# A change to a kernel

A Trainium2 kernel in Tile for eight cores. Each change is traced through the code before it is run; then its result is given, and at the end why.

## The inputs

From the reference program:

~~~python
D_MODEL = 1024
BATCH = 1
SEQ = 4096
DEPTH = 1
MIX_WIDTH = D_MODEL
CONV_WIDTH = MIX_WIDTH // 2
ATTN_HEADS = 8
HEAD_DIM = (MIX_WIDTH - CONV_WIDTH) // ATTN_HEADS
ATTN_WIDTH = ATTN_HEADS * HEAD_DIM
CONV_K = 3
DILATED_CONFIGS = ((128, 1), (512, 4), (2048, 16))
Q_BLOCK = 128
NUM_BUCKETS = 32
MAX_DISTANCE = 1024
EPS = 1e-6
NEG = -1e30
kernel_name = "hybrid_shortconv_dilated_attn_block"
_drawn_inputs = setup_float32
def setup_float32(seed: int = 0) -> dict:
    key = jax.random.key(0)
    ks = jax.random.split(key, 9)
    proj_cols = 4 * CONV_WIDTH + 4 * ATTN_WIDTH
    x = jax.random.normal(ks[0], (BATCH, SEQ, D_MODEL), jnp.float32)
    norm_w = 1.0 + 0.05 * jax.random.normal(ks[1], (D_MODEL,), jnp.float32)
    w_in = jax.random.normal(ks[2], (D_MODEL, proj_cols), jnp.float32) * D_MODEL ** -0.5
    conv_w = jax.random.normal(ks[3], (CONV_K, CONV_WIDTH), jnp.float32) * CONV_K ** -0.5
    conv_b = 0.01 * jax.random.normal(ks[4], (CONV_WIDTH,), jnp.float32)
    q_norm_w = 1.0 + 0.05 * jax.random.normal(ks[5], (HEAD_DIM,), jnp.float32)
    k_norm_w = 1.0 + 0.05 * jax.random.normal(ks[6], (HEAD_DIM,), jnp.float32)
    rel_bias = 0.5 * jax.random.normal(ks[7], (NUM_BUCKETS, ATTN_HEADS), jnp.float32)
    w_out = jax.random.normal(ks[8], (MIX_WIDTH, D_MODEL), jnp.float32) * MIX_WIDTH ** -0.5
    return {"x": x, "norm_w": norm_w, "w_in": w_in, "conv_w": conv_w, "conv_b": conv_b,
            "q_norm_w": q_norm_w, "k_norm_w": k_norm_w, "rel_bias": rel_bias, "w_out": w_out}
def setup_float32(seed=0):
    import zlib
    import numpy as np
    out = dict(_drawn_inputs(seed))
    spreads = {}
    factors = {'conv_b': 8.0, 'q_norm_w': 8.0, 'k_norm_w': 8.0, 'rel_bias': 3.227}
    for name, (base, spread) in spreads.items():
        noise = np.random.default_rng([zlib.crc32(name.encode()), seed]).standard_normal(out[name].shape)
        drawn = base * np.exp(spread * noise) if base else spread * noise
        out[name] = __import__('jax').numpy.asarray(drawn.astype(out[name].dtype))
    for name, factor in factors.items():
        out[name] = (out[name] * factor).astype(out[name].dtype)
    return out
def setup_inputs():
    return {k: jnp.asarray(v).astype(jnp.bfloat16) for k, v in setup_float32(0).items()}
~~~

## The kernel

This version passes the check below.

~~~python
import contextlib
import math
import numpy as np
import concourse.bass as bass
from concourse import mybir
F32 = mybir.dt.float32
F16 = mybir.dt.float16
BF16 = mybir.dt.bfloat16
ACT = mybir.ActivationFunctionType
ALU = mybir.AluOpType
ALL = [list(range(8))]
NEG = -1e30
EPS = 1e-6
DIL = (1, 4, 16)
def input_shard_spec():
    return {}
def _bucket(rel):
    n = np.abs(rel)
    nf = np.maximum(n, 1).astype(np.float32)
    large = 8 + (np.log(nf / np.float32(8)) / np.float32(math.log(128.0)) * np.float32(8)).astype(np.int32)
    large = np.minimum(large, 15)
    return np.where(rel > 0, 16, 0) + np.where(n < 8, n, large)
def _consts():
    onehot = np.zeros((33, 3, 512), np.float32)
    for g, d in enumerate(DIL):
        for i in range(512):
            rel = i - 255
            if abs(rel) <= 64:
                onehot[int(_bucket(np.array(rel * d))), g, i] = 1.0
            else:
                onehot[32, g, i] = NEG
    p = np.arange(128)
    sel = np.zeros((128, 40, 128), np.float32)
    s = 0
    for d in (4, 16):
        w = 128 // d
        for r in range(d):
            sel[:, s, :] = (p[None, :] % d == r) & (p[None, :] // d == p[:, None] % w)
            s += 1
    for d in (4, 16):
        w = 128 // d
        for t in range(d):
            sel[:, s, :] = (p[None, :] // w == t) & (p[None, :] % w == p[:, None] // d)
            s += 1
    msk = np.zeros((128, 40), np.float32)
    msk[:, 0:4] = p[:, None] // 32 == np.arange(4)[None]
    msk[:, 4:20] = p[:, None] // 8 == np.arange(16)[None]
    msk[:, 20:24] = p[:, None] % 4 == np.arange(4)[None]
    msk[:, 24:40] = p[:, None] % 16 == np.arange(16)[None]
    blk = np.kron(np.eye(2), np.ones((64, 64))) / 64.0
    return onehot, sel, msk, blk
def kernel(tc, ins, outs):
    nc = tc.nc
    import ml_dtypes
    from concourse.libnrt import PhysicalAddress, get_dma_mask_from_physical, logical_to_physical_core_id
    bf = ml_dtypes.bfloat16
    xf = ins["x"].rearrange("b s d -> (b s) d")
    outf = outs[0].rearrange("b s d -> (b s) d")
    onehot_np, sel_np, msk_np, blk_np = _consts()
    hm_np = np.ones((8, 8, 1), np.float32)
    hm_np[0, 0] = 0.0
    hm_np[7, 7] = 0.0
    blob_np = np.concatenate([np.eye(128), blk_np, msk_np], axis=1)
    c_blob = nc.inline_tensor(blob_np.astype(bf), name="c_blob")
    c_onehot = nc.inline_tensor(onehot_np.astype(bf).reshape(33, 1536), name="c_onehot")
    c_sel = nc.inline_tensor(sel_np.astype(bf).reshape(128, 40 * 128), name="c_sel")
    c_hm = nc.inline_tensor(hm_np, name="c_hm")
    bline = nc.dram_tensor("bline", [3, 128 * 512 + 512], BF16)
    vdram = nc.dram_tensor("vdram", [4096, 64], F16)
    KB = 1024
    ET = mybir.EngineType
    pid = nc.partition_id()
    first = pid == 0
    nc.scalar.preload_act_table_set("natural_log_exp_and_others")
    with (
        tc.sbuf_pool(name="const", bufs=1) as cp,
        tc.sbuf_pool(name="ovl", bufs=1) as op,
        tc.sbuf_pool(name="work", bufs=2) as wp,
        tc.psum_pool(name="ps", bufs=4) as pp,
        contextlib.ExitStack() as stack,
    ):
        stack.enter_context(tc.manual_schedule(engines={ET.PE, ET.Activation, ET.DVE, ET.Pool}))
        nwB = cp.tile([128, 1024], BF16, name="nwB")
        nc.scalar.dma_start(out=nwB[:], in_=ins["norm_w"].rearrange("(o c) -> o c", o=1).to_broadcast((128, 1024)))
        xs = cp.tile([128, 4, 1024], BF16, name="xs")
        for j in range(4):
            nc.sync.dma_start(out=xs[:, j, :], in_=xf[bass.ds(pid * 128 + 1024 * j, 128), :])
        zero = cp.tile([128, 512], BF16, name="zero")
        nc.vector.memset(zero[:], 0.0)
        epsb = cp.tile([128, 1], F32, name="epsb")
        nc.vector.memset(epsb[:], EPS)
        blob = cp.tile([128, 296], BF16, name="blob")
        nc.scalar.dma_start(out=blob[:], in_=c_blob[:, :])
        blk, msk = blob[:, 128:256], blob[:, 256:296]
        rb = cp.tile([33, 1], BF16, name="rb")
        nc.vector.memset(rb[:], 1.0)
        nc.gpsimd.dma_start(out=rb[0:32, :], in_=ins["rel_bias"][:, bass.ds(pid, 1)], allow_slow_non_contiguous=True)
        small = cp.tile([128, 2], BF16, name="small")
        nc.gpsimd.dma_start(out=small[0:64, 0:1], in_=ins["q_norm_w"].rearrange("(c o) -> c o", o=1))
        nc.gpsimd.dma_start(out=small[64:128, 0:1], in_=ins["k_norm_w"].rearrange("(c o) -> c o", o=1))
        onehot = cp.tile([33, 3, 512], BF16, name="onehot")
        nc.gpsimd.dma_start(out=onehot[:], in_=c_onehot.rearrange("k (g w) -> k g w", g=3))
        ident = cp.tile([128, 128], F16, name="ident")
        nc.vector.tensor_copy(out=ident[:], in_=blob[:, 0:128])
        wsrc = ins["w_in"].rearrange("(k p) c -> p k c", p=128)
        wsec = {}
        def load_sec(name, sec, off):
            wsec[name] = op.tile([128, 8, 512], BF16, name="w" + name, offset=off)
            nc.sync.dma_start(out=wsec[name][:], in_=wsrc[:, :, 512 * sec : 512 * sec + 512])
        load_sec("v", 6, 16 * KB)
        wqk = op.tile([128, 8, 2, 512], BF16, name="wqk", offset=0)
        for hh in range(2):
            for s in range(2):
                c0 = 2048 + 512 * s + 256 * hh
                nc.sync.dma_start(out=wqk[:, :, s, 256 * hh : 256 * hh + 256], in_=wsrc[:, :, c0 : c0 + 256])
        xh = cp.tile([8, 1024], BF16, name="xh")
        nc.sync.dma_start(out=xh[0:1, :], in_=xf[bass.ds((pid * 128 + 4095) & 4095, 1), :])
        nc.sync.dma_start(out=xh[1:4, :], in_=xf[1023 : 1023 + 3072, :].rearrange("(j r) d -> j r d", j=3)[:, bass.ds(pid * 128, 1), :])
        nc.sync.dma_start(out=xh[4:7, :], in_=xf[128 : 128 + 3072, :].rearrange("(j r) d -> j r d", j=3)[:, bass.ds(pid * 128, 1), :])
        nc.sync.dma_start(out=xh[7:8, :], in_=xf[bass.ds((pid * 128 + 3200) & 4095, 1), :])
        hm = cp.tile([8, 1], F32, name="hm")
        nc.sync.dma_start(out=hm[:], in_=c_hm[bass.ds(pid, 1), :, :].rearrange("o r c -> (o r) c"))
        cwr = cp.tile([16, 128], BF16, name="cwr")
        nc.sync.dma_start(out=cwr[0:12, :], in_=ins["conv_w"].rearrange("t (b c) -> (t b) c", c=128))
        nc.sync.dma_start(out=cwr[12:16, :], in_=ins["conv_b"].rearrange("(b c) -> b c", c=128))
        load_sec("za", 7, 24 * KB)
        load_sec("zc", 3, 32 * KB)
        load_sec("gb", 1, 40 * KB)
        load_sec("u", 0, 48 * KB)
        load_sec("gc", 2, 56 * KB)
        sel = cp.tile([128, 40, 128], BF16, name="sel")
        nc.sync.dma_start(out=sel[:], in_=c_sel.rearrange("p (s q) -> p s q", s=40))
        woc = cp.tile([128, 4, 1024], BF16, name="woc")
        nc.sync.dma_start(out=woc[:], in_=ins["w_out"][0:512, :].rearrange("(b p) n -> p b n", p=128))
        warm = pp.tile([128, 512], F32, name="O", bufs=2)
        def dummies(n):
            for i in range(n):
                nc.tensor.matmul(warm[:], zero[:, 0:128], zero[:], start=True, stop=True, skip_group_check=True)
        dummies(14)
        hT = op.tile([128, 8, 4, 128], F16, name="hT", offset=96 * KB)
        hTh = cp.tile([128, 8, 8], F16, name="hTh")
        vs = op.tile([128, 8, 4, 64], F16, name="vs", offset=72 * KB)
        def norm_scale(src, n):
            ss = wp.tile([128, 1], F32, name="ss", bufs=4)
            junk = wp.tile([128, 1024], BF16, name="junk", bufs=1)
            nc.scalar.activation(out=junk[0:n, :], in_=src, func=ACT.Square, accum_out=ss[0:n, :])
            lg = wp.tile([128, 1], F32, name="lg", bufs=4)
            nc.scalar.activation(out=lg[0:n, :], in_=ss[0:n, :], func=ACT.Ln, scale=1.0 / 1024, bias=epsb[0:n, :])
            rs = wp.tile([128, 1], F32, name="rs", bufs=4)
            nc.scalar.activation(out=rs[0:n, :], in_=lg[0:n, :], func=ACT.Exp, scale=-0.5)
            return rs
        def norm_mul(src, rs, n):
            hn = wp.tile([128, 1024], F16, name="hn", bufs=2)
            nc.vector.scalar_tensor_tensor(out=hn[0:n, :], in0=src, scalar=rs[0:n, :], in1=nwB[0:n, :], op0=ALU.mult, op1=ALU.mult)
            return hn
        def v_proj(j):
            ps = pp.tile([128, 512], F32, name="mm", bufs=2)
            for k in range(8):
                nc.tensor.matmul(ps[:], hT[:, k, j, :], wsec["v"][:, k, :], start=(k == 0), stop=(k == 7))
            nc.scalar.copy(out=vs[:, :, j, :], in_=ps[:].rearrange("p (h e) -> p h e", h=8))
        rss = [norm_scale(xs[:, j, :], 128) for j in range(4)]
        for j in range(4):
            hn = norm_mul(xs[:, j, :], rss[j], 128)
            pt = pp.tile([128, 8, 128], F16, name="s")
            for k in range(8):
                nc.tensor.transpose(pt[:, k, :], hn[:, 128 * k : 128 * k + 128], ident[:])
            if j % 2:
                nc.scalar.copy(out=hT[:, :, j, :], in_=pt[:])
            else:
                nc.vector.tensor_copy(out=hT[:, :, j, :], in_=pt[:])
            if j:
                v_proj(j - 1)
            else:
                dummies(4)
        nrm = cp.tile([128, 1], F32, name="nrm")
        nc.vector.tensor_copy(out=nrm[:], in_=small[:, 0:1])
        nc.vector.tensor_scalar(out=nrm[0:64, :], in0=nrm[0:64, :], scalar1=0.125, scalar2=None, op0=ALU.mult)
        v_proj(3)
        with tc.collective(replica_groups=ALL, shared_outs=[vdram[:, :]], sems=1, stream="v") as cc:
            inc = cc.remote_dma_broadcast_einops(
                vdram.rearrange("(j r t) e -> t r j e", j=4, r=8), vs[:], remote_sem=cc.sems[0], rearrange="R t S j e -> S t R j e")
            cc.wait_inc(cc.sems[0], inc, acquire=[vdram[:, :]])
        qks = op.tile([128, 4, 8, 128], F16, name="qks", offset=64 * KB)
        lhsb = cp.tile([33, 128], BF16, name="lhsb")
        bl = cp.tile([128, 3, 512], BF16, name="bl")
        tab = cp.tile([128, 3, 384], BF16, name="tab")
        cw = cp.tile([128, 16], F32, name="cw")
        def qk_proj(h):
            ps = pp.tile([128, 512], F32, name="mm", bufs=2) if h % 2 else pp.tile([128, 512], F32, name="s")
            for k in range(8):
                for s in range(2):
                    nc.tensor.matmul(ps[64 * s : 64 * s + 64, :], wqk[:, k, s, 64 * h : 64 * h + 64], hT[:, k, :, :],
                                     start=(k == 0), stop=(k == 7))
            sq = wp.tile([128, 512], BF16, name="sq")
            nc.scalar.activation(out=sq[:], in_=ps[:], func=ACT.Square)
            return ps, sq
        def qk_norm(h, ps, sq):
            pn = pp.tile([128, 512], F32, name="O", bufs=2)
            nc.tensor.matmul(pn[:], blk, sq[:], start=True, stop=True)
            lg = wp.tile([128, 512], F32, name="f5", bufs=4)
            nc.scalar.activation(out=lg[:], in_=pn[:], func=ACT.Ln, bias=epsb[:])
            rs = wp.tile([128, 512], F32, name="f5", bufs=4)
            nc.scalar.activation(out=rs[:], in_=lg[:], func=ACT.Exp, scale=-0.5)
            nc.vector.scalar_tensor_tensor(out=qks[:, :, h, :], in0=ps[:].rearrange("p (j t) -> p j t", j=4), scalar=nrm[:],
                                           in1=rs[:].rearrange("p (j t) -> p j t", j=4),
                                           op0=ALU.mult, op1=ALU.mult)
        def bias_line(g):
            if g == 0:
                nc.vector.tensor_copy(out=lhsb[:], in_=rb[:].to_broadcast((33, 128)))
            pb = pp.tile([128, 512], F32, name="s")
            nc.tensor.matmul(pb[:], lhsb[:], onehot[:, g, :], start=True, stop=True)
            nc.vector.tensor_copy(out=bl[:, g, :], in_=pb[:])
        prev = None
        for h in range(8):
            cur = qk_proj(h)
            if prev:
                qk_norm(h - 1, *prev)
            prev = cur
            if h < 3:
                bias_line(h)
            elif h == 3:
                nc.scalar.dma_start(out=bline[:, 0 : 128 * 512].rearrange("g (q w) -> q g w", w=512), in_=bl[:])
                rsh = norm_scale(xh[:], 8)
                nc.vector.tensor_tensor(out=rsh[0:8, :], in0=rsh[0:8, :], in1=hm[:], op=ALU.mult)
                hnh = norm_mul(xh[:], rsh, 8)
            elif h == 5:
                pt = pp.tile([128, 8, 8], F16, name="s")
                for k in range(8):
                    nc.tensor.transpose(pt[:, k, :], hnh[0:8, 128 * k : 128 * k + 128], ident[0:8, 0:8])
                nc.vector.tensor_copy(out=hTh[:], in_=pt[:])
            elif h == 6:
                nc.scalar.dma_start(out=tab[:], in_=bline[:, 127 : 127 + 128 * 511].rearrange("g (q w) -> q g w", w=511)[:, :, 0:384])
                pw = pp.tile([128, 16], F32, name="s")
                nc.tensor.matmul(pw[:], cwr[:], ident[0:16, 0:16], start=True, stop=True)
                nc.vector.tensor_scalar(out=cw[:], in0=pw[:], scalar1=0.5, scalar2=None, op0=ALU.mult)
        NT = {0: 32, 1: 8, 2: 2}
        def tiles_of(half):
            return {
                0: [(0, 0, 16 * half + t) for t in range(16)],
                1: [(1, r, 4 * half + t) for r in range(4) for t in range(4)],
                2: [(2, r, half) for r in range(16)],
            }
        def start_of(g, pi):
            return min(max(2 * pi - 1, 0), 2 * NT[g] - 4)
        asil = cp.tile([128, 4, 4, 128], BF16, name="asil")
        pc = cp.tile([128, 4, 4, 130], BF16, name="pc")
        yc = cp.tile([128, 4, 512], BF16, name="yc")
        v4s = "p (j t) -> p j t"
        def silu2(ps, out):
            th = wp.tile([128, 512], F32, name="f5", bufs=4)
            nc.scalar.activation(out=th[:], in_=ps[:], func=ACT.Tanh, scale=0.5)
            nc.vector.scalar_tensor_tensor(out=out, in0=th[:], scalar=1.0, in1=ps[:], op0=ALU.add, op1=ALU.mult)
        us = {}
        def post(name, cb, ps):
            if name == "za":
                silu2(ps, asil[:, cb, :, :].rearrange("p j t -> p (j t)"))
            elif name == "zc":
                silu2(ps, yc[:, cb, :])
            elif name == "gb":
                nc.vector.tensor_tensor(out=yc[:, cb, :], in0=ps[:], in1=yc[:, cb, :], op=ALU.mult)
            elif name == "u":
                us[cb] = wp.tile([128, 512], F32, name="f5", bufs=4)
                nc.vector.tensor_copy(out=us[cb][:], in_=ps[:])
            else:
                nc.vector.tensor_tensor(out=pc[:, cb, :, 1:129], in0=ps[:].rearrange(v4s, j=4), in1=us[cb][:].rearrange(v4s, j=4), op=ALU.mult)
                t = wp.tile([128, 4, 128], F32, name="cv")
                nc.gpsimd.tensor_scalar(out=t[:], in0=pc[:, cb, :, 1:129], scalar1=cw[:, 4 + cb : 5 + cb], scalar2=cw[:, 12 + cb : 13 + cb],
                                        op0=ALU.mult, op1=ALU.add)
                for off, tap in ((0, 0), (2, 8)):
                    t2 = wp.tile([128, 4, 128], F32, name="cv2", bufs=1)
                    nc.gpsimd.tensor_scalar(out=t2[:], in0=pc[:, cb, :, off : off + 128], scalar1=cw[:, tap + cb : tap + cb + 1], scalar2=1.0,
                                            op0=ALU.mult, op1=ALU.mult)
                    nc.gpsimd.tensor_tensor(out=t[:], in0=t[:], in1=t2[:], op=ALU.add)
                nc.gpsimd.tensor_tensor(out=yc[:, cb, :].rearrange(v4s, j=4), in0=t[:], in1=yc[:, cb, :].rearrange(v4s, j=4), op=ALU.mult)
        def projections(items):
            late = None
            for name, cb in items:
                if name == "halo":
                    ph = pp.tile([128, 2, 4, 2, 4], F32, name="O", bufs=2)
                    for s, nm_ in enumerate(("u", "gc")):
                        for c in range(4):
                            for k in range(8):
                                nc.tensor.matmul(ph[:, s, c, :, :], wsec[nm_][:, k, 128 * c : 128 * c + 128], hTh[:, k, :],
                                                 start=(k == 0), stop=(k == 7))
                            if late:
                                post(*late)
                                late = None
                            yield
                    uh = wp.tile([128, 4, 2, 4], F32, name="uh", bufs=1)
                    nc.vector.tensor_copy(out=uh[:], in_=ph[:, 0])
                    nc.vector.tensor_tensor(out=pc[:, :, :, 0:130:129].rearrange("p b j s -> p b s j"), in0=ph[:, 1], in1=uh[:], op=ALU.mult)
                    continue
                ps = pp.tile([128, 512], F32, name="mm", bufs=2)
                for k in range(8):
                    nc.tensor.matmul(ps[:], wsec[name][:, k, 128 * cb : 128 * cb + 128], hT[:, k, :, :], start=(k == 0), stop=(k == 7))
                    if k == 4 and late:
                        post(*late)
                    if k < 7:
                        yield
                late = (name, cb, ps)
                yield
            if late:
                for _ in range(3):
                    yield
                post(*late)
        zap = projections([("za", m) for m in range(4)])
        for _ in range(5):
            next(zap)
        qk_norm(7, *prev)
        qkT = op.tile([128, 4096], F16, name="qkT", offset=80 * KB)
        with tc.collective(replica_groups=ALL, shared_outs=[qkT[:]], sems=1, stream="qk") as cc:
            inc = 0
            for j in range(4):
                inc += cc.remote_dma_broadcast_einops(
                    qkT[:, 1024 * j : 1024 * j + 1024].rearrange("p (r t) -> p r t", r=8), qks[:, j, :, :], remote_sem=cc.sems[0],
                    rearrange="R p S t -> S p R t")
            cc.wait_inc(cc.sems[0], inc, acquire=[qkT[:]])
        qksw = op.tile([128, 4096], F16, name="qksw", offset=88 * KB)
        nc.sync.dma_start(out=qksw[0:64, :], in_=qkT[64:128, :])
        nc.sync.dma_start(out=qksw[64:128, :], in_=qkT[0:64, :])
        for _ in zap:
            pass
        va = [qkT[:].rearrange("p (i d) -> p d i", d=d) for d in DIL]
        vb = [qksw[:].rearrange("p (i d) -> p d i", d=d) for d in DIL]
        P, NM, DN = {}, {}, {}
        def scores(half, steps):
            tl = tiles_of(half)
            for g in range(3):
                P[half, g] = op.tile([128, 16, 256], F16, name=f"P{half}{g}", offset=24 * KB * half + 8 * KB * (2 - g))
            nm = NM[half] = wp.tile([128, 3, 16], F32, name="nm")
            dn = DN[half] = wp.tile([128, 3, 16], F32, name="dn")
            for g in (2, 1, 0):
                for i0 in range(0, 16, 2):
                    pst = []
                    for i in (i0, i0 + 1):
                        _, r, pi = tl[g][i]
                        s = start_of(g, pi)
                        qs, ks = slice(128 * pi, 128 * pi + 128), slice(64 * s, 64 * s + 256)
                        ps = pp.tile([128, 256], F32, name="s")
                        if i % 2 == 0:
                            nc.tensor.matmul(ps[:], va[g][0:64, r, qs], vb[g][0:64, r, ks], start=True, stop=True)
                        else:
                            nc.tensor.matmul(ps[:], vb[g][64:128, r, qs], va[g][64:128, r, ks], start=True, stop=True)
                        pst.append((ps, 128 - (128 * pi - 64 * s)))
                    for i, (ps, o) in zip((i0, i0 + 1), pst):
                        sp = wp.tile([128, 256], F32, name="sp", bufs=4)
                        nc.vector.tensor_tensor_reduce(out=sp[:], in0=ps[:], in1=tab[:, g, o : o + 256], scale=-1.0,
                                                       scalar=3e38, op0=ALU.add, op1=ALU.min, accum_out=nm[:, g, i : i + 1])
                        nc.scalar.activation(out=P[half, g][:, i, :], in_=sp[:], func=ACT.Exp, scale=-1.0, bias=nm[:, g, i : i + 1],
                                             accum_out=dn[:, g, i : i + 1])
                    steps(8 * (2 - g) + i0 // 2)
        vt = {}
        def load_v():
            v1o = op.tile([128, 31, 64], F16, name="v1o", offset=64 * KB)
            nc.sync.dma_start(out=v1o[:], in_=vdram[64 : 64 + 31 * 128, :].rearrange("(n p) e -> p n e", p=128))
            for n in range(31):
                vt[(0, 0, 2 * n + 1)] = v1o[:, n, :]
            v1e = op.tile([128, 4, 64], F16, name="v1e", offset=64 * KB + 3968)
            nc.sync.dma_start(out=v1e[:, 0:2, :], in_=vdram[0:256, :].rearrange("(n p) e -> p n e", p=128))
            nc.sync.dma_start(out=v1e[:, 2:4, :], in_=vdram[4096 - 256 : 4096, :].rearrange("(n p) e -> p n e", p=128))
            for i, n in enumerate((0, 2, 60, 62)):
                vt[(0, 0, n)] = v1e[:, i, :]
            v4 = op.tile([128, 15, 4, 64], F16, name="v4", offset=64 * KB + 4480)
            nc.sync.dma_start(out=v4[:, 0:8, :, :].rearrange("p n r e -> p n (r e)"), in_=vdram.rearrange("(n p r) e -> p n (r e)", p=128, r=4))
            nc.sync.dma_start(out=v4[:, 8:15, :, :].rearrange("p n r e -> p n (r e)"),
                              in_=vdram[256 : 256 + 7 * 512, :].rearrange("(n p r) e -> p n (r e)", p=128, r=4))
            for r in range(4):
                for n in range(8):
                    vt[(1, r, 2 * n)] = v4[:, n, r, :]
                for n in range(7):
                    vt[(1, r, 2 * n + 1)] = v4[:, 8 + n, r, :]
            v16 = op.tile([128, 2, 16, 64], F16, name="v16", offset=64 * KB + 12160)
            nc.sync.dma_start(out=v16[:].rearrange("p n d e -> p n (d e)"), in_=vdram.rearrange("(n p d) e -> p n (d e)", n=2, d=16))
            for n in range(2):
                for r in range(16):
                    vt[(2, r, 2 * n)] = v16[:, n, r, :]
        COM = {}
        def weights_a(half, g):
            nm, dn = NM[half], DN[half]
            if half not in COM:
                COM[half] = wp.tile([128, 3, 2, 16], F32, name="com")
            com = COM[half]
            d, m0, s0 = ((4, 0, 0), (16, 4, 4))[g - 1]
            n = 16 // d
            st = wp.tile([128, d, 4, n], BF16, name=f"st{g}")
            for q, src in ((0, nm), (2, dn)):
                sv = src[:, g, :].rearrange("p (r n) -> p r n", n=n)
                nc.vector.tensor_copy(out=st[:, :, q, :], in_=sv)
                nc.vector.tensor_tensor(out=st[:, :, q + 1, :], in0=sv, in1=st[:, :, q, :], op=ALU.subtract)
            X = wp.tile([128, d, 4 * n, d], BF16, name=f"X{g}", bufs=1)
            nc.vector.tensor_tensor(
                out=X[:],
                in0=st[:].rearrange("p r q n -> p r (q n)").unsqueeze(3).to_broadcast((128, d, 4 * n, d)),
                in1=msk[:, m0 : m0 + d].unsqueeze(1).unsqueeze(1).to_broadcast((128, d, 4 * n, d)),
                op=ALU.mult)
            yield
            pm = pp.tile([128, 64], F32, name="O", bufs=2)
            for r in range(d):
                nc.tensor.matmul(pm[:], sel[:, s0 + r, :], X[:, r, :, :].rearrange("p q t -> p (q t)"),
                                 start=(r == 0), stop=(r == d - 1))
            yield
            lo = wp.tile([128, 64], F32, name="lo")
            nc.vector.tensor_copy(out=lo[:], in_=pm[:])
            lov = lo[:].rearrange("p (a b n) -> p a b n", a=2, b=2)
            nc.vector.tensor_tensor(out=com[:, g, :, :], in0=lov[:, :, 0, :], in1=lov[:, :, 1, :], op=ALU.add)
            yield
        WG = {}
        def weights_b(half):
            nm, dn, com = NM[half], DN[half], COM[half]
            nc.vector.tensor_copy(out=com[:, 0, 0, :], in_=nm[:, 0, :])
            nM = wp.tile([128, 16], F32, name="nM")
            nc.vector.tensor_tensor(out=nM[:], in0=com[:, 0, 0, :], in1=com[:, 1, 0, :], op=ALU.min)
            nc.vector.tensor_tensor(out=nM[:], in0=nM[:], in1=com[:, 2, 0, :], op=ALU.min)
            ew = wp.tile([128, 3, 16], F32, name="ew")
            nc.vector.tensor_tensor(out=ew[:], in0=nM[:].unsqueeze(1).to_broadcast((128, 3, 16)), in1=com[:, :, 0, :], op=ALU.subtract)
            nc.vector.tensor_copy(out=com[:, 0, 1, :], in_=dn[:, 0, :])
            nc.scalar.activation(out=ew[:], in_=ew[:], func=ACT.Exp)
            yield
            zt = wp.tile([128, 3, 16], F32, name="zt")
            nc.vector.scalar_tensor_tensor(out=zt[:], in0=ew[:], scalar=2.0, in1=com[:, :, 1, :], op0=ALU.mult, op1=ALU.mult)
            zs = wp.tile([128, 16], F32, name="zs")
            nc.vector.tensor_tensor(out=zs[:], in0=zt[:, 0, :], in1=zt[:, 1, :], op=ALU.add)
            nc.vector.tensor_tensor(out=zs[:], in0=zs[:], in1=zt[:, 2, :], op=ALU.add)
            nc.vector.reciprocal(zs[:], zs[:])
            wg = wp.tile([128, 3, 16], F32, name="wg")
            nc.vector.tensor_tensor(out=wg[:, 0, :], in0=ew[:, 0, :], in1=zs[:], op=ALU.mult)
            w16 = wp.tile([128, 2, 16], F16, name="w16")
            nc.vector.tensor_tensor(out=w16[:], in0=ew[:, 1:3, :], in1=zs[:].unsqueeze(1).to_broadcast((128, 2, 16)), op=ALU.mult)
            yy = {}
            for g, d, m0, s0 in ((1, 4, 20, 20), (2, 16, 24, 24)):
                npair = 16 // d
                X = yy[g] = wp.tile([128, d, d, npair], F16, name=f"Y{g}", bufs=1)
                src = w16[:, g - 1, :].rearrange("p (n t) -> p t n", t=d)
                nc.vector.tensor_tensor(
                    out=X[:],
                    in0=src.unsqueeze(2).to_broadcast((128, d, d, npair)),
                    in1=msk[:, m0 : m0 + d].unsqueeze(1).unsqueeze(3).to_broadcast((128, d, d, npair)),
                    op=ALU.mult)
            yield
            pm = pp.tile([128, 2, 16], F32, name="O", bufs=2)
            for g, d, m0, s0 in ((1, 4, 20, 20), (2, 16, 24, 24)):
                for t in range(d):
                    nc.tensor.matmul(pm[:, g - 1, :], sel[:, s0 + t, :], yy[g][:, t, :, :].rearrange("p r n -> p (r n)"),
                                     start=(t == 0), stop=(t == d - 1))
            yield
            nc.vector.tensor_copy(out=wg[:, 1:3, :], in_=pm[:])
            WG[half] = wg
            yield
        def groups_of(j):
            jj = j % 2
            groups = [(0, [8 * jj + 4 * b + t for t in (t0, t0 + 1) for b in range(2)], 128) for t0 in (0, 2)]
            groups += [(1, [4 * r + 2 * jj + b for r in (r0, r0 + 1) for b in range(2)], 128) for r0 in (0, 2)]
            groups += [(2, list(range(8 * q, 8 * q + 8)), 64) for q in range(2)]
            return groups
        units = [(j, gi) for j in range(4) for gi in range(6)]
        PTS, OS, started = {}, {}, {}
        def att_scale(u, engs):
            j, gi = units[u]
            g, idx, nq = groups_of(j)[gi]
            if g == 2 and j % 2:
                return
            half = j // 2
            wg = WG[half]
            for n, i in enumerate(idx):
                pslice, w1 = P[half, g][:, i, :], wg[:, g, i : i + 1]
                e = engs[n % len(engs)]
                if e == "P":
                    nc.gpsimd.tensor_scalar(out=pslice, in0=pslice, scalar1=w1, scalar2=1.0, op0=ALU.mult, op1=ALU.mult)
                elif e == "D":
                    nc.vector.tensor_scalar(out=pslice, in0=pslice, scalar1=w1, scalar2=None, op0=ALU.mult)
                else:
                    nc.scalar.mul(pslice, pslice, w1)
        def att_T(u):
            j, gi = units[u]
            g, idx, nq = groups_of(j)[gi]
            half, jj = j // 2, j % 2
            qs = slice(0, 128) if nq == 128 else slice(64 * jj, 64 * jj + 64)
            pt = pp.tile([128, len(idx), 2, nq], F16, name="s")
            for n, i in enumerate(idx):
                for c in range(2):
                    nc.tensor.transpose(pt[:, n, c, :], P[half, g][qs, i, 128 * c : 128 * c + 128], ident[qs, qs])
            PT = PTS[u] = wp.tile([128, len(idx), 2, nq], F16, name="PT", bufs=3)
            if u % 3 == 2:
                nc.vector.tensor_copy(out=PT[:], in_=pt[:])
            else:
                nc.scalar.copy(out=PT[:], in_=pt[:])
        def att_PV(u):
            j, gi = units[u]
            half = j // 2
            tl = tiles_of(half)
            g, idx, nq = groups_of(j)[gi]
            if gi == 0:
                OS[j] = pp.tile([128, 512], F32, name="O", bufs=2)
                started[j] = set()
            O, PT, beg = OS[j], PTS[u], started[j]
            for n0 in range(0, len(idx), 2):
                for c in range(2):
                    for n in (n0, n0 + 1):
                        _, r, pi = tl[g][idx[n]]
                        lhs = vt[(g, r, start_of(g, pi) + 2 * c)]
                        if g == 0:
                            b = (pi % 8) // 4
                            parts = [(b, O[64 * b : 64 * b + 64, 128 * (pi % 4) : 128 * (pi % 4) + 128], slice(0, 128))]
                        elif g == 1:
                            b = pi % 2
                            parts = [(b, O[64 * b : 64 * b + 64, :].rearrange("p (i d) -> p d i", d=4)[:, r, :], slice(0, 128))]
                        else:
                            parts = [(b, O[64 * b : 64 * b + 64, :].rearrange("p (i d) -> p d i", d=16)[:, r, :],
                                      slice(32 * b, 32 * b + 32)) for b in range(2)]
                        for b, o_ap, cs in parts:
                            nc.tensor.matmul(o_ap, lhs, PT[:, n, c, cs], start=(b not in beg), stop=True,
                                             skip_group_check=True)
                            beg.add(b)
        def chip(arm):
            rank = arm.logical % 8
            phys = [logical_to_physical_core_id(arm.logical - rank + r, arm.node_id_4) for r in range(8)]
            pas = [PhysicalAddress.from_phys(p, node_id=arm.node_id_4) for p in phys]
            return rank, phys, pas
        YR, PA = {}, {}
        def y_send(j):
            ysend = wp.tile([128, 512], BF16, name="ysend")
            nc.scalar.copy(out=ysend[:], in_=OS[j][:])
            yr = YR[j] = wp.tile([128, 4, 128], BF16, name="yr")
            with tc.collective(replica_groups=ALL, shared_outs=[yr[:]], sems=1, stream=f"y{j}") as cc:
                for arm in tc.SwitchCoreId([mybir.EngineType.Pool]):
                    rank, phys, pas = chip(arm)
                    rows = slice(64 * (rank % 2), 64 * (rank % 2) + 64)
                    for d in range(8):
                        dst = (rank + d) % 8
                        b = dst // 4
                        cc.remote_dma(yr[rows, rank // 2, :], ysend[64 * b : 64 * b + 64, 128 * (dst % 4) : 128 * (dst % 4) + 128],
                                      remote_sem=cc.sems[0], pid=pas[dst].pnc, routing_id=pas[dst].rid,
                                      dma_engine_mask=get_dma_mask_from_physical(phys[rank], phys[dst]))
                    cc.wait_inc(cc.sems[0], sum(get_dma_mask_from_physical(p, phys[rank]).bit_count() for p in phys), acquire=[yr[:]])
        def o_conv(j):
            for n in range(2):
                PA[j, n] = pp.tile([128, 512], F32, name="mm", bufs=2)
                for cb in range(4):
                    nc.tensor.matmul(PA[j, n][:], yc[:, cb, 128 * j : 128 * j + 128], woc[:, cb, 512 * n : 512 * n + 512],
                                     start=(cb == 0), stop=False)
        def o_attn(j):
            ya = wp.tile([128, 4, 128], BF16, name="ya")
            nc.vector.tensor_tensor(out=ya[:], in0=YR[j][:], in1=asil[:, :, j, :], op=ALU.mult)
            res = wp.tile([128, 2, 512], BF16, name="res")
            offs = ((56, 96), (80, 88), (0, 8), (16, 56))[j]
            gat = [op.tile([128, 8, 512], BF16, name=f"gat{j}{n}", offset=offs[n] * KB) for n in range(2)]
            for n in range(2):
                cs = slice(512 * n, 512 * n + 512)
                pa = PA[j, n]
                for m in range(4):
                    nc.tensor.matmul(pa[:], ya[:, m, :], woa[:, m, cs], start=False, stop=(m == 3))
                nc.vector.tensor_tensor(out=res[:, n, :], in0=pa[:], in1=xs[:, j, cs], op=ALU.add)
                with tc.collective(replica_groups=ALL, shared_outs=[gat[n][:]], sems=1, stream=f"o{j}{n}") as cc:
                    for arm in tc.SwitchCoreId([mybir.EngineType.Pool]):
                        rank, phys, pas = chip(arm)
                        masks = [get_dma_mask_from_physical(p, phys[0]) for p in phys]
                        cc.remote_dma(gat[n][:, rank, :], res[:, n, :], remote_sem=cc.sems[0], pid=pas[0].pnc, routing_id=pas[0].rid,
                                      dma_engine_mask=masks[rank])
                        if rank == 0:
                            cc.wait_inc(cc.sems[0], sum(m.bit_count() for m in masks), acquire=[gat[n][:]])
                nc.sync.dma_start(out=outf[1024 * j : 1024 * j + 1024, cs].rearrange("(r p) n -> p r n", r=8), in_=gat[n][:], cond=first)
        zproj = projections([("zc", cb) for cb in range(4)] + [("gb", cb) for cb in range(4)])
        cproj = projections([("halo", 0)] + [(nm_, cb) for cb in range(4) for nm_ in ("u", "gc")])
        def run(gen, n):
            for _ in range(n):
                if next(gen, gen) is gen:
                    break
        wa = {}
        def steps0(t):
            run(zproj, 3)
            if t in (9, 17):
                wa[0] = weights_a(0, 2 if t == 9 else 1)
            if t in (9, 11, 13, 17, 19, 21):
                run(wa[0], 1)
        def steps1(t):
            run(cproj, 3)
            if t == 0:
                wa[2] = weights_b(0)
            if t < 5:
                run(wa[2], 1)
            if t == 5:
                for u in range(12):
                    att_scale(u, "P")
            if t in (9, 17):
                wa[1] = weights_a(1, 2 if t == 9 else 1)
            if t in (9, 11, 13, 17, 19, 21):
                run(wa[1], 1)
        scores(0, steps0)
        load_v()
        run(zproj, 999)
        scores(1, steps1)
        run(cproj, 999)
        woa = op.tile([128, 4, 1024], BF16, name="woa", offset=48 * KB)
        nc.sync.dma_start(out=woa[:], in_=ins["w_out"][512:1024, :].rearrange("(b p) n -> p b n", p=128))
        wb = weights_b(1)
        att_T(0)
        att_T(1)
        for u in range(24):
            j, gi = units[u]
            if u < 5:
                run(wb, 1)
            if u + 2 < 24:
                att_T(u + 2)
            if 4 < u and u + 6 < 24 and u >= 6:
                att_scale(u + 6, "DDA")
            att_PV(u)
            if gi == 5:
                y_send(j)
            if j and gi == 1:
                o_conv(j - 1)
            if j and gi == 4:
                o_attn(j - 1)
        o_conv(3)
        o_attn(3)
~~~

## The check

Each version is built for the chip and then run in the instruction-level simulator with its race detector on. The run must end, and the outputs must be finite and agree with the reference within bounds. A version can fail by a data race, a semaphore race, a deadlock, NaN or inf, wrong values, a read of memory that it has not written, or a refusal by the build. The simulator fills memory that was never written with NaN and refuses most reads of bytes that still belong to an earlier tile. Tile gives a tile its slot at its first write; tiles of one tag take their slots in the order in which the code first writes them, while other ready work may be reordered; a deadlock over slots is found when the kernel is built.

## Change 1, to the kernel above

~~~diff
--- before.py
+++ after.py
@@ -76,7 +76,7 @@
         tc.sbuf_pool(name="const", bufs=1) as cp,
         tc.sbuf_pool(name="ovl", bufs=1) as op,
         tc.sbuf_pool(name="work", bufs=2) as wp,
-        tc.psum_pool(name="ps", bufs=4) as pp,
+        tc.psum_pool(name="ps", bufs=3) as pp,
         contextlib.ExitStack() as stack,
     ):
         stack.enter_context(tc.manual_schedule(engines={ET.PE, ET.Activation, ET.DVE, ET.Pool}))
@@ -154,7 +154,7 @@
             nc.vector.scalar_tensor_tensor(out=hn[0:n, :], in0=src, scalar=rs[0:n, :], in1=nwB[0:n, :], op0=ALU.mult, op1=ALU.mult)
             return hn
         def v_proj(j):
-            ps = pp.tile([128, 512], F32, name="mm", bufs=2)
+            ps = pp.tile([128, 512], F32, name="mm", bufs=3)
             for k in range(8):
                 nc.tensor.matmul(ps[:], hT[:, k, j, :], wsec["v"][:, k, :], start=(k == 0), stop=(k == 7))
             nc.scalar.copy(out=vs[:, :, j, :], in_=ps[:].rearrange("p (h e) -> p h e", h=8))
@@ -186,7 +186,7 @@
         tab = cp.tile([128, 3, 384], BF16, name="tab")
         cw = cp.tile([128, 16], F32, name="cw")
         def qk_proj(h):
-            ps = pp.tile([128, 512], F32, name="mm", bufs=2) if h % 2 else pp.tile([128, 512], F32, name="s")
+            ps = pp.tile([128, 512], F32, name="mm", bufs=3) if h % 2 else pp.tile([128, 512], F32, name="s")
             for k in range(8):
                 for s in range(2):
                     nc.tensor.matmul(ps[64 * s : 64 * s + 64, :], wqk[:, k, s, 64 * h : 64 * h + 64], hT[:, k, :, :],
@@ -219,7 +219,7 @@
             if h < 3:
                 bias_line(h)
             elif h == 3:
-                nc.scalar.dma_start(out=bline[:, 0 : 128 * 512].rearrange("g (q w) -> q g w", w=512), in_=bl[:])
+                nc.sync.dma_start(out=bline[:, 0 : 128 * 512].rearrange("g (q w) -> q g w", w=512), in_=bl[:])
                 rsh = norm_scale(xh[:], 8)
                 nc.vector.tensor_tensor(out=rsh[0:8, :], in0=rsh[0:8, :], in1=hm[:], op=ALU.mult)
                 hnh = norm_mul(xh[:], rsh, 8)
@@ -229,7 +229,7 @@
                     nc.tensor.transpose(pt[:, k, :], hnh[0:8, 128 * k : 128 * k + 128], ident[0:8, 0:8])
                 nc.vector.tensor_copy(out=hTh[:], in_=pt[:])
             elif h == 6:
-                nc.scalar.dma_start(out=tab[:], in_=bline[:, 127 : 127 + 128 * 511].rearrange("g (q w) -> q g w", w=511)[:, :, 0:384])
+                nc.sync.dma_start(out=tab[:], in_=bline[:, 127 : 127 + 128 * 511].rearrange("g (q w) -> q g w", w=511)[:, :, 0:384])
                 pw = pp.tile([128, 16], F32, name="s")
                 nc.tensor.matmul(pw[:], cwr[:], ident[0:16, 0:16], start=True, stop=True)
                 nc.vector.tensor_scalar(out=cw[:], in0=pw[:], scalar1=0.5, scalar2=None, op0=ALU.mult)
@@ -246,34 +246,32 @@
         pc = cp.tile([128, 4, 4, 130], BF16, name="pc")
         yc = cp.tile([128, 4, 512], BF16, name="yc")
         v4s = "p (j t) -> p j t"
-        def silu2(ps, out):
-            th = wp.tile([128, 512], F32, name="f5", bufs=4)
-            nc.scalar.activation(out=th[:], in_=ps[:], func=ACT.Tanh, scale=0.5)
-            nc.vector.scalar_tensor_tensor(out=out, in0=th[:], scalar=1.0, in1=ps[:], op0=ALU.add, op1=ALU.mult)
         us = {}
-        def post(name, cb, ps):
-            if name == "za":
-                silu2(ps, asil[:, cb, :, :].rearrange("p j t -> p (j t)"))
-            elif name == "zc":
-                silu2(ps, yc[:, cb, :])
-            elif name == "gb":
-                nc.vector.tensor_tensor(out=yc[:, cb, :], in0=ps[:], in1=yc[:, cb, :], op=ALU.mult)
-            elif name == "u":
+        dg = cp.tile([128, 12, 128], BF16, name="dg")
+        def posts(name, cb, ps):
+            if name in ("za", "zc"):
+                th = wp.tile([128, 512], F32, name="f5", bufs=4)
+                out = asil[:, cb, :, :].rearrange("p j t -> p (j t)") if name == "za" else yc[:, cb, :]
+                return [(1, lambda: nc.scalar.activation(out=th[:], in_=ps[:], func=ACT.Tanh, scale=0.5)),
+                        (6, lambda: nc.vector.scalar_tensor_tensor(out=out, in0=th[:], scalar=1.0, in1=ps[:], op0=ALU.add, op1=ALU.mult))]
+            if name == "gb":
+                return [(2, lambda: nc.vector.tensor_tensor(out=yc[:, cb, :], in0=ps[:], in1=yc[:, cb, :], op=ALU.mult))]
+            if name == "u":
                 us[cb] = wp.tile([128, 512], F32, name="f5", bufs=4)
-                nc.vector.tensor_copy(out=us[cb][:], in_=ps[:])
-            else:
-                nc.vector.tensor_tensor(out=pc[:, cb, :, 1:129], in0=ps[:].rearrange(v4s, j=4), in1=us[cb][:].rearrange(v4s, j=4), op=ALU.mult)
-                t = wp.tile([128, 4, 128], F32, name="cv")
-                nc.gpsimd.tensor_scalar(out=t[:], in0=pc[:, cb, :, 1:129], scalar1=cw[:, 4 + cb : 5 + cb], scalar2=cw[:, 12 + cb : 13 + cb],
-                                        op0=ALU.mult, op1=ALU.add)
-                for off, tap in ((0, 0), (2, 8)):
-                    t2 = wp.tile([128, 4, 128], F32, name="cv2", bufs=1)
-                    nc.gpsimd.tensor_scalar(out=t2[:], in0=pc[:, cb, :, off : off + 128], scalar1=cw[:, tap + cb : tap + cb + 1], scalar2=1.0,
-                                            op0=ALU.mult, op1=ALU.mult)
-                    nc.gpsimd.tensor_tensor(out=t[:], in0=t[:], in1=t2[:], op=ALU.add)
-                nc.gpsimd.tensor_tensor(out=yc[:, cb, :].rearrange(v4s, j=4), in0=t[:], in1=yc[:, cb, :].rearrange(v4s, j=4), op=ALU.mult)
+                return [(2, lambda: nc.vector.tensor_copy(out=us[cb][:], in_=ps[:]))]
+            if name == "gc":
+                return [(2, lambda: nc.vector.tensor_tensor(out=pc[:, cb, :, 1:129], in0=ps[:].rearrange(v4s, j=4),
+                                                            in1=us[cb][:].rearrange(v4s, j=4), op=ALU.mult))]
+            return [(2, lambda: nc.vector.scalar_tensor_tensor(out=yc[:, cb, :], in0=ps[:], scalar=cw[:, 12 + cb : 13 + cb], in1=yc[:, cb, :],
+                                                               op0=ALU.add, op1=ALU.mult))]
         def projections(items):
-            late = None
+            late = []
+            def tick():
+                for e in late:
+                    e[0] -= 1
+                for e in [e for e in late if e[0] <= 0]:
+                    late.remove(e)
+                    e[1]()
             for name, cb in items:
                 if name == "halo":
                     ph = pp.tile([128, 2, 4, 2, 4], F32, name="O", bufs=2)
@@ -282,27 +280,28 @@
                             for k in range(8):
                                 nc.tensor.matmul(ph[:, s, c, :, :], wsec[nm_][:, k, 128 * c : 128 * c + 128], hTh[:, k, :],
                                                  start=(k == 0), stop=(k == 7))
-                            if late:
-                                post(*late)
-                                late = None
+                            tick()
                             yield
                     uh = wp.tile([128, 4, 2, 4], F32, name="uh", bufs=1)
                     nc.vector.tensor_copy(out=uh[:], in_=ph[:, 0])
                     nc.vector.tensor_tensor(out=pc[:, :, :, 0:130:129].rearrange("p b j s -> p b s j"), in0=ph[:, 1], in1=uh[:], op=ALU.mult)
                     continue
-                ps = pp.tile([128, 512], F32, name="mm", bufs=2)
-                for k in range(8):
-                    nc.tensor.matmul(ps[:], wsec[name][:, k, 128 * cb : 128 * cb + 128], hT[:, k, :, :], start=(k == 0), stop=(k == 7))
-                    if k == 4 and late:
-                        post(*late)
-                    if k < 7:
+                ps = pp.tile([128, 512], F32, name="mm", bufs=3)
+                n = 3 if name == "cv" else 8
+                for k in range(n):
+                    if name == "cv":
+                        lhs, rhs = dg[:, 4 * k + cb, :], pc[:, cb, :, k : k + 128]
+                    else:
+                        lhs, rhs = wsec[name][:, k, 128 * cb : 128 * cb + 128], hT[:, k, :, :]
+                    nc.tensor.matmul(ps[:], lhs, rhs, start=(k == 0), stop=(k == n - 1))
+                    tick()
+                    if k < n - 1:
                         yield
-                late = (name, cb, ps)
+                late += [list(e) for e in posts(name, cb, ps)]
                 yield
-            if late:
-                for _ in range(3):
-                    yield
-                post(*late)
+            while late:
+                tick()
+                yield
         zap = projections([("za", m) for m in range(4)])
         for _ in range(5):
             next(zap)
@@ -318,6 +317,8 @@
         qksw = op.tile([128, 4096], F16, name="qksw", offset=88 * KB)
         nc.sync.dma_start(out=qksw[0:64, :], in_=qkT[64:128, :])
         nc.sync.dma_start(out=qksw[64:128, :], in_=qkT[0:64, :])
+        for n in range(12):
+            nc.vector.tensor_scalar(out=dg[:, n, :], in0=blob[:, 0:128], scalar1=cw[:, n : n + 1], scalar2=None, op0=ALU.mult)
         for _ in zap:
             pass
         va = [qkT[:].rearrange("p (i d) -> p d i", d=d) for d in DIL]
@@ -332,19 +333,20 @@
             for g in (2, 1, 0):
                 for i0 in range(0, 16, 2):
                     pst = []
+                    pair = pp.tile([128, 2, 256], F32, name="s")
                     for i in (i0, i0 + 1):
                         _, r, pi = tl[g][i]
                         s = start_of(g, pi)
                         qs, ks = slice(128 * pi, 128 * pi + 128), slice(64 * s, 64 * s + 256)
-                        ps = pp.tile([128, 256], F32, name="s")
+                        ps = pair[:, i % 2, :]
                         if i % 2 == 0:
-                            nc.tensor.matmul(ps[:], va[g][0:64, r, qs], vb[g][0:64, r, ks], start=True, stop=True)
+                            nc.tensor.matmul(ps, va[g][0:64, r, qs], vb[g][0:64, r, ks], start=True, stop=True)
                         else:
-                            nc.tensor.matmul(ps[:], vb[g][64:128, r, qs], va[g][64:128, r, ks], start=True, stop=True)
+                            nc.tensor.matmul(ps, vb[g][64:128, r, qs], va[g][64:128, r, ks], start=True, stop=True)
                         pst.append((ps, 128 - (128 * pi - 64 * s)))
                     for i, (ps, o) in zip((i0, i0 + 1), pst):
                         sp = wp.tile([128, 256], F32, name="sp", bufs=4)
-                        nc.vector.tensor_tensor_reduce(out=sp[:], in0=ps[:], in1=tab[:, g, o : o + 256], scale=-1.0,
+                        nc.vector.tensor_tensor_reduce(out=sp[:], in0=ps, in1=tab[:, g, o : o + 256], scale=-1.0,
                                                        scalar=3e38, op0=ALU.add, op1=ALU.min, accum_out=nm[:, g, i : i + 1])
                         nc.scalar.activation(out=P[half, g][:, i, :], in_=sp[:], func=ACT.Exp, scale=-1.0, bias=nm[:, g, i : i + 1],
                                              accum_out=dn[:, g, i : i + 1])
@@ -531,10 +533,10 @@
                         cc.remote_dma(yr[rows, rank // 2, :], ysend[64 * b : 64 * b + 64, 128 * (dst % 4) : 128 * (dst % 4) + 128],
                                       remote_sem=cc.sems[0], pid=pas[dst].pnc, routing_id=pas[dst].rid,
                                       dma_engine_mask=get_dma_mask_from_physical(phys[rank], phys[dst]))
-                    cc.wait_inc(cc.sems[0], sum(get_dma_mask_from_physical(p, phys[rank]).bit_count() for p in phys), acquire=[yr[:]])
+                cc.wait_inc(cc.sems[0], 96, acquire=[yr[:]])
         def o_conv(j):
             for n in range(2):
-                PA[j, n] = pp.tile([128, 512], F32, name="mm", bufs=2)
+                PA[j, n] = pp.tile([128, 512], F32, name="mm", bufs=3)
                 for cb in range(4):
                     nc.tensor.matmul(PA[j, n][:], yc[:, cb, 128 * j : 128 * j + 128], woc[:, cb, 512 * n : 512 * n + 512],
                                      start=(cb == 0), stop=False)
@@ -553,14 +555,16 @@
                 with tc.collective(replica_groups=ALL, shared_outs=[gat[n][:]], sems=1, stream=f"o{j}{n}") as cc:
                     for arm in tc.SwitchCoreId([mybir.EngineType.Pool]):
                         rank, phys, pas = chip(arm)
-                        masks = [get_dma_mask_from_physical(p, phys[0]) for p in phys]
                         cc.remote_dma(gat[n][:, rank, :], res[:, n, :], remote_sem=cc.sems[0], pid=pas[0].pnc, routing_id=pas[0].rid,
-                                      dma_engine_mask=masks[rank])
-                        if rank == 0:
-                            cc.wait_inc(cc.sems[0], sum(m.bit_count() for m in masks), acquire=[gat[n][:]])
+                                      dma_engine_mask=get_dma_mask_from_physical(phys[rank], phys[0]))
+                        if rank:
+                            for i in range(6):
+                                cc.remote_dma(gat[n][:, i, 0:16], res[:, n, 0:16], remote_sem=cc.sems[0], pid=pas[rank].pnc,
+                                              routing_id=pas[rank].rid, dma_engine_mask=get_dma_mask_from_physical(phys[rank], phys[rank]))
+                    cc.wait_inc(cc.sems[0], 96, acquire=[gat[n][:]])
                 nc.sync.dma_start(out=outf[1024 * j : 1024 * j + 1024, cs].rearrange("(r p) n -> p r n", r=8), in_=gat[n][:], cond=first)
-        zproj = projections([("zc", cb) for cb in range(4)] + [("gb", cb) for cb in range(4)])
-        cproj = projections([("halo", 0)] + [(nm_, cb) for cb in range(4) for nm_ in ("u", "gc")])
+        zproj = projections([("zc", cb) for cb in range(4)] + [("gb", cb) for cb in range(4)] + [("halo", 0)])
+        cproj = projections([("u", cb) for cb in range(4)] + [("gc", 0), ("gc", 1), ("cv", 0), ("gc", 2), ("cv", 1), ("gc", 3), ("cv", 2), ("cv", 3)])
         def run(gen, n):
             for _ in range(n):
                 if next(gen, gen) is gen:
@@ -572,12 +576,17 @@
                 wa[0] = weights_a(0, 2 if t == 9 else 1)
             if t in (9, 11, 13, 17, 19, 21):
                 run(wa[0], 1)
+        woa = op.tile([128, 4, 1024], BF16, name="woa", offset=48 * KB)
+        def load_woa():
+            nc.sync.dma_start(out=woa[:], in_=ins["w_out"][512:1024, :].rearrange("(b p) n -> p b n", p=128))
         def steps1(t):
-            run(cproj, 3)
+            run(cproj, 3 + t % 2)
             if t == 0:
                 wa[2] = weights_b(0)
             if t < 5:
                 run(wa[2], 1)
+            if t == 14:
+                load_woa()
             if t == 5:
                 for u in range(12):
                     att_scale(u, "P")
@@ -590,8 +599,6 @@
         run(zproj, 999)
         scores(1, steps1)
         run(cproj, 999)
-        woa = op.tile([128, 4, 1024], BF16, name="woa", offset=48 * KB)
-        nc.sync.dma_start(out=woa[:], in_=ins["w_out"][512:1024, :].rearrange("(b p) n -> p b n", p=128))
         wb = weights_b(1)
         att_T(0)
         att_T(1)
~~~

### Trace

1. The hunks, in order.
 - The PSUM pool default goes from 4 to 3, so tag `s` has 3 slots.
 - `mm` goes from 2 to 3 in `v_proj`, `qk_proj`, the projections and `o_conv`.
 - The `bline` store and `tab` load move from the scalar to the sync queue.
 - `silu2` and `post` become `posts`, a list of (delay, lambda). New const tile `dg` [128,12,128] BF16. Tiles `cv`, `cv2` and the Pool convolution go.
 - `projections` gets `tick()` and an item `cv` of three matmuls.
 - Twelve DVE writes fill `dg`.
 - `scores` puts two score blocks into one `pair` [128,2,256] F32 of tag `s`.
 - `y_send` waits for a constant 96 outside the switch. `o_attn` waits for 96 on every rank, with six self-DMAs on ranks 1 to 7.
 - The halo moves from `cproj` to the end of `zproj`, and `cproj` is reordered.
 - `run(cproj, 3 + t % 2)`, and `woa` is loaded at t = 14.

2. PSUM space. `s` 3 + `mm` 3 + `O` 2 = 8 banks of 2 KiB. `pair` is 2·256·4 = 2048 bytes, exactly one bank. `pt` [128,8,128] F16 is also 2048 bytes. All 8 banks are used and none is exceeded.

3. SBUF space. `dg` adds 12·128·2 = 3072 bytes per partition. `cv` (2·2048) and `cv2` (2048) free 6144. The total falls.

4. Does tag `s` with 3 slots starve? In `qk_proj`, even h takes an `s` tile that is read last in `qk_norm(h)`, issued at h+1. At h = 0 to 2 there is also one bias tile each, evacuated at once by DVE. Live at once: at most two. In the attention loop each `att_T` tile is copied to `PT` directly after its transposes. Closed.

5. `mm` with 3 slots, za and zc. The slot of za0 is held until its delay-6 lambda, which runs in the next item at k = 5. The third item can start in another slot. For `gc2, cv1, gc3, cv2`: `cv2` needs the slot of `gc2`, whose post (delay 2) runs at k = 1 of `cv1`. `cv3` needs the slot of `cv1`, posted at k = 1 of `gc3`. Closed.

6. Do the lambdas bind wrong variables? Each `posts` call has its own `th`, `out`, `cb`, `ps`. `us[cb]` is looked up late, but its key is that call's `cb` and the entry is set only once per cb. Closed.

7. Tag `f5` has 4 slots. `cproj` now runs u0 to u3 before any `gc`, so `us[0..3]` are four live tiles. The zc lambdas with `th` all ran under `run(zproj, 999)`. `cv` takes no `f5`. The `gc` posts read `us[0]` to `us[3]` and no fifth tile is needed. Exactly four, closed.

8. Convolution order. `pc[:, cb, :, 1:129]` is written by the `gc` post at the second tick after its item. gc0 is posted at k = 1 of gc1, before cv0. gc1 is posted at k = 1 of cv0, before cv1. gc2 at k = 1 of cv1, before cv2. gc3 at k = 1 of cv2, before cv3. Columns 0 and 129 come from the halo, finished by `run(zproj, 999)` before `scores(1, steps1)`. Every byte has its writer first.

9. Convolution values. `cw` column tap·4 + cb holds half the tap and columns 12 to 15 half the bias. `dg[:, 4*k+cb, :]` is the identity times column 4k + cb, halving a bf16 value exactly. The rhs `pc[:, cb, :, k:k+128]` shifts as the old `off` 0, centre 1 and `off` 2 did. The post computes (ps + cw[12+cb])·yc, the same as before. Operands are bf16 in SBUF and 512 columns fill one bank. `cw` is written at h = 6, before the `dg` loop. Closed.

10. Halo in `zproj`. 8 items × 8 yields = 64, then 8 halo yields, 72 = 24·3. The halo first writes `O` at t = 21, while `pm` of `weights_a(0, 1)`, written at t = 19, is read in the same t = 21. Two slots suffice. `hTh` is written at h = 5. The last copies run in `run(zproj, 999)`. Closed.

11. `woa` at 48 to 56 KiB lies over `wu`. Its load is at t = 14, after 15·3 + 7 = 52 steps of `cproj`. The u items take 32, and the halo read `wu` earlier. P tiles of half 1 lie at 24 to 48 KiB. All readers are issued first, so Tile can order the load after them. Closed.

12. Sync-queue `bline` and `tab`: the load reads what the store wrote. Tile records that dependency on the DRAM tensor and generates the wait. The last element read, 127 + 127·511 + 383 = 65407, is below 65536. Closed.

13. The 96. The old wait in `y_send` was the sum of mask bits over eight senders, and for `o_attn` on rank 0 likewise. Six self-DMAs reach 96 if the self mask has 16 bits. The mask function is not printed, so whether the sums are 96 cannot be derived here. The self-DMAs write six distinct rows `i` of the local `gat`, so they do not overlap. No fault is shown.

14. The score pair. Even i runs `nc.tensor.matmul(ps, va[g][0:64, r, qs], vb[g][0:64, r, ks], ...)`; odd i uses `[64:128]`. First trip: g = 2, i = 0 contracts partitions 0 to 63 into `pair[:, 0, :]`, bytes 0 to 1023. i = 1 contracts 64 to 127 into `pair[:, 1, :]`, bytes 1024 to 2047. The last trip, g = 0, i = 14 and 15, is the same. The K = 64 operands start at partitions 0 and 64, so these are two row tiles, and both write all four quadrants of one bank. Before, each had its own bank.

15. Does anything order the two? Both are on PE with no wait between them. The byte ranges are disjoint, and `start=True` on the second clears only written-bits, harmless as nothing accumulates. The Trainium skill's PSUM page says different row tiles cannot access one PSUM bank at the same time, that software must synchronise them, and that two such writes of one tiling mode into one bank and quadrant raise a collision or give silently wrong sums. The TensorE page says matmuls on distinct row groups run concurrently, starting about 4 ns apart. In-order start and end does not separate them: 256 columns take over 100 ns.

16. Does Tile insert the order? It serialises same-bank pairs of two engines, while two TensorE instructions get queue order only, which is explicitly not enough across row tiles. The suspicion stays open and becomes a finding. The zc or u matmuls come in `steps(...)`, after both matmuls of the pair, so no full-row matmul stands between them.

17. Other shared banks. `qk_proj` uses two column tiles with all rows. `att_PV` uses column halves with 128 rows. `att_T` for g = 2 keeps one `qs` per tile, hence one row tile. Only `pair` mixes row tiles. The DVE read of `pair[:, 0, :]` against the odd matmul is a two-engine pair in one tensor, which Tile orders.

18. Weighing. Slots, convolution, halo, overlay and values close. The constant 96 rests on an unseen function. The score pair breaks a stated bank rule on every trip, first at g = 2, i0 = 0 of `scores(0, ...)`. The forecast is a PSUM bank conflict between two unordered PE writes. The remaining doubt is whether the simulator models row-tile concurrency; if not, the values would be right.

Verdict before the run: it fails with a data race (chance of passing: 36 in 100).

### Result

The version failed with a data race.

~~~text
concourse.bass_interp.WorkerRaceCondition: Worker process crashed during simulation: 1 (exit code 1), 2 (exit code 1), 3 (exit code 1), 5 (exit code 1), 6 (exit code 1), 7 (exit code 1), 8 (exit code 1)
Worker 1 raised bass_rust.PsumBankConflict: PSUM bank conflict (core 0): PE WRITE(s_646) and the earlier PE WRITE(s_646) both use PSUM bank 4, partitions 0-31, and nothing orders them: the earlier instruction is PE instruction #526 and engine PE is only synchronized with PE instructions through #476. PSUM collision: two Tensor Engine matmuls from different row tiles (stationary operands at SBUF partitions 0 and 64, tiling mode 64x128) write the same PSUM bank quadrant (partitions 0-127 and 0-127) without ordering. The PE array runs different row tiles of one tiling mode concurrently; on trn2 t [cut]
Prior Instruction I-647 :  PE Matmult wait:S[DMAHW5_88]>=64 out=[dt.float32@s_646_set:[[512, 128], [1, 256]]] in=[dt.float16@qksw_583_set:[[4096, 64], [16, 256]], dt.float16@qkT_574_set:[[4096, 64], [16, 128]]] start_tensor_calc=True stop_tensor_calc=True tile_size=(64, 128) tile_position=(0, 0) ldweights=False  layer=timed_kernel
Current Instruction I-648 :  PE Matmult out=[dt.float32@s_646_set+256:[[512, 128], [1, 256]]] in=[dt.float16@qkT_574_set+262145:[[4096, 64], [16, 256]], dt.float16@qksw_583_set+262145:[[4096, 64], [16, 128]]] start_tensor_calc=True stop_tensor_calc=True tile_size=(64, 128) tile_position=(64, 0) ldweights=False  update:S[PE_88]+=2 layer=timed_kernel
Prior Instruction Traceback:
File "kernel.py", line 597, in kernel
scores(0, steps0)
File "kernel.py", line 343, in scores
nc.tensor.matmul(ps, va[g][0:64, r, qs], vb[g][0:64, r, ks], start=True, stop=True)
~~~

## Trying a fix

Steps 14 and 15 already found this: I-647 and I-648 are the i = 0 and i = 1 matmuls of the first `pair`, s_646 and s_646+256, in bank 4, with operands at partitions 0 and 64. A repair must give each bank one row tile. Choosing the half per pair keeps `pair` and its three slots.

~~~diff
--- before.py
+++ after.py
@@ -340,5 +340,5 @@
                         qs, ks = slice(128 * pi, 128 * pi + 128), slice(64 * s, 64 * s + 256)
                         ps = pair[:, i % 2, :]
-                        if i % 2 == 0:
+                        if i0 % 4 == 0:
                             nc.tensor.matmul(ps, va[g][0:64, r, qs], vb[g][0:64, r, ks], start=True, stop=True)
                         else:
~~~

Both matmuls of a pair now use the same 64 partitions, and neighbouring pairs use the other half in another bank. Since `qksw` holds the swapped halves of `qkT`, either branch gives the same scores. A slot changes row tile only after the DVE reads of its last pair, which waited for PE. No bank or byte is added. The risk left is a later fault that this one hid, chiefly the count of 96 in `y_send` and `o_attn`. Chance of passing: 84 in 100.

The patched version passed the check.

The run confirms that the clash of the two row tiles is gone and that the 96 waits hold in this simulator; the patched version was not run on a chip. The patch cures the fault: each `pair` tile takes writes from one row tile, with no added wait. It keeps the two-block tile and the slot counts. One row tile per bank is not the only repair, as the try had it: the rule is also met by an explicit order between the two matmuls. No other printed place needs mending.

## Why change 1 failed

The rule is on the Trainium skill's PSUM page: different row tiles may not access one PSUM bank at the same time, and software must order them; queue order does not. Before the change, each score matmul had its own `ps = pp.tile([128, 256], F32, name="s")`, hence its own bank.

A chip would be harmed too: that page reports error 1004 from four fp32 columns per matmul up, and these write 256.

The trace in hindsight. Steps 14 to 16 decided it. Step 10 recounts correctly: three advances per call put the 65th, where the halo first writes `O`, at t = 21; the second `run(wa[0], 1)` of that generator, at t = 19, writes `pm`, and the third, at t = 21, reads it. Step 7's order and step 11's 52 also recount correctly. Step 7 misplaces the zc lambdas: the last of them runs at the 38th advance of `zproj`, in `steps0` at t = 12, so none is left for `run(zproj, 999)`. Its conclusion stands, since all have run before any u item. Step 13 rested on the unprinted mask function; the patched version leaves the 96 waits as they are and passes. The first result settles step 18's doubt: the detector models row tiles.

To carry over. When two matmuls write one PSUM bank, check which SBUF partitions each contracts: different row tiles of one tiling mode that write the same quadrant of the bank need separate banks, one common row tile or an order between them (their own, or one that follows from other waits), even at disjoint columns.
